# A change to a kernel

A Trainium2 kernel in raw Bass. Each change is traced through the code before it is run; then its result is given, and at the end why.

## The inputs

From the reference program:

~~~python
D_MODEL = 2048
BATCH = 1
SEQ = 256
DEPTH = 1
DEC_BATCH = 8
DEC_SEQ = 8
PAST_LEN = 2048
PAGE_SIZE = 128
MIX_W = D_MODEL
A_W = MIX_W // 2
A_HD = 64
A_HEADS = A_W // A_HD
W_LORA = 64
A_LORA = 64
G_LORA = 160
RWKV_PROJ = 3 * A_W + W_LORA + A_LORA + G_LORA
R_W = MIX_W - A_W
R_HEADS = 8
R_HD = R_W // R_HEADS
RET_PROJ = 4 * R_W
PROJ = RWKV_PROJ + RET_PROJ
RET_CHUNK = 128
N_GROUPS = 4
E_PER_GROUP = 8
N_EXPERTS = N_GROUPS * E_PER_GROUP
TOP_K = 2
D_EXPERT = D_MODEL // 4
MOE_BLOCK = 128
NORM_EPS = 1e-6
LNX_EPS = 64e-5
DECAY_SCALE = math.exp(-0.5)
kernel_name = 'hymba_rwkv7_retnet_hmoe_step'
_drawn_inputs = setup_inputs
def setup_inputs(seed: int = 0) -> dict:
    key = jax.random.key(seed)
    ks = jax.random.split(key, 32)
    nrm = lambda k, shape, s: jax.random.normal(k, shape, jnp.float32) * s
    L = DEPTH
    return {
        'x_prompt': nrm(ks[0], (BATCH, SEQ, D_MODEL), 1.0),
        'x_sample': nrm(ks[1], (DEC_BATCH, DEC_SEQ, D_MODEL), 1.0),
        'state_rwkv_shift': nrm(ks[2], (L, DEC_BATCH, RWKV_PROJ), 1.0),
        'state_rwkv_wkv': nrm(ks[3], (L, DEC_BATCH, A_HEADS, A_HD, A_HD), 0.5),
        'state_retention': nrm(ks[4], (L, DEC_BATCH, R_HEADS, R_HD, R_HD), 0.5),
        'norm_mix_g': 1.0 + nrm(ks[5], (L, D_MODEL), 0.05),
        'w_in': nrm(ks[6], (L, D_MODEL, PROJ), D_MODEL ** -0.5),
        'mu_shift': jax.random.uniform(ks[7], (L, RWKV_PROJ), jnp.float32),
        'decay_w0': nrm(ks[8], (L, A_W), 0.5),
        'decay_up': nrm(ks[9], (L, W_LORA, A_W), W_LORA ** -0.5),
        'iclr_a0': nrm(ks[10], (L, A_W), 0.3),
        'iclr_up': nrm(ks[11], (L, A_LORA, A_W), A_LORA ** -0.5),
        'gate_up': nrm(ks[12], (L, G_LORA, A_W), G_LORA ** -0.5),
        'k_k': 0.85 + nrm(ks[13], (L, A_W), 0.05),
        'k_a': 1.0 + nrm(ks[14], (L, A_W), 0.05),
        'r_k': nrm(ks[15], (L, A_HEADS, A_HD), 0.1),
        'lnx_g': 1.0 + nrm(ks[16], (L, A_W), 0.05),
        'lnx_b': nrm(ks[17], (L, A_W), 0.02),
        'w_out': nrm(ks[18], (L, MIX_W, D_MODEL), MIX_W ** -0.5),
        'norm_ffn_g': 1.0 + nrm(ks[19], (L, D_MODEL), 0.05),
        'router_coarse': nrm(ks[20], (L, D_MODEL, N_GROUPS), D_MODEL ** -0.5),
        'router_fine': nrm(ks[21], (L, N_GROUPS, D_MODEL, E_PER_GROUP), D_MODEL ** -0.5),
        'exp_w_gate': nrm(ks[22], (L, N_EXPERTS, D_MODEL, D_EXPERT), D_MODEL ** -0.5),
        'exp_w_up': nrm(ks[23], (L, N_EXPERTS, D_MODEL, D_EXPERT), D_MODEL ** -0.5),
        'exp_w_down': nrm(ks[24], (L, N_EXPERTS, D_EXPERT, D_MODEL), D_EXPERT ** -0.5),
        'norm_final_g': 1.0 + nrm(ks[25], (D_MODEL,), 0.05),
    }
def setup_inputs(seed=0):
    import zlib
    import numpy as np
    out = dict(_drawn_inputs(seed))
    spreads = {}
    factors = {'k_k': 3.02, 'lnx_b': 3.372}
    for name, (base, spread) in spreads.items():
        noise = np.random.default_rng([zlib.crc32(name.encode()), seed]).standard_normal(out[name].shape)
        drawn = base * np.exp(spread * noise) if base else spread * noise
        out[name] = __import__('jax').numpy.asarray(drawn.astype(out[name].dtype))
    for name, factor in factors.items():
        out[name] = (out[name] * factor).astype(out[name].dtype)
    return out
~~~

## The kernel

This version passes the check below. Parts that the changes do not touch are left out, as marked.

~~~python
from contextlib import ExitStack
import concourse.bass as bass
from concourse import mybir
F32 = mybir.dt.float32
ALU = mybir.AluOpType
ACT = mybir.ActivationFunctionType
AX_X = mybir.AxisListType.X
P = 128
D = 2048
KT = D // P
TP, NS, TS = 256, 8, 8
T = TP + NS * TS
PAST_LEN = 2048
PAIRS = 8
HD = 64
# ... lines 16 to 41 left out
NE, NG, EG = 32, 4, 8
F = 512
CAP = 32
ROUNDS = T // CAP
QUAD = 4
# ... lines 47 to 51 left out
TT_ = [(0, P), (P, P), (TP, NS * TS)]
# ... lines 53 to 74 left out
def build_program(nc, xT, win, w_out, params, lora_mu, shT, lora_w, gmix, cst, head_cst,
# ... lines 76 to 78 left out
    with ctx:
# ... lines 80 to 82 left out
        def sb(n):
            at = place[0]
            place[0] += n
            assert place[0] <= WORDS, place[0]
            return arena[:, at:at + n]
# ... lines 88 to 104 left out
        ident, hsum, rotm, m0T = kc(128), kc(128), kc(128), kc(128)
        ones = sbt(128)
# ... lines 107 to 109 left out
        tri = kc(128)
# ... lines 111 to 137 left out
        S, RH, SA = sb(P), sb(P), sb(P)
        RTs, RHs, SAs = sb(192), sb(P), sb(P)
        S0 = sb(NS * P).rearrange("p (s n) -> p s n", s=NS)
        SAx, Vx, So = (sb(NS * HD).rearrange("p (s n) -> p s n", s=NS) for _ in range(3))
# ... lines 142 to 148 left out
        R1, R2 = sb(P), sb(P)
        eps = sbt(2)
        gt = sb(T)
        Rs0 = sb(NS * P).rearrange("p (s n) -> p s n", s=NS)
        Vrx = sb(NS * P).rearrange("p (s n) -> p s n", s=NS)
        assert place[0] <= top[0], (place[0], top[0])
        place[0] = NSLOT_C * SLOT
        x1 = sb(3 * D).rearrange("p (t n) -> p t n", t=3)
# ... lines 157 to 173 stand in the diff
        lf, lf2, q8, oh1, oh2 = (sb(3 * EG).rearrange("p (t n) -> p t n", t=3) for _ in range(5))
        over, cmx = sb(ROUNDS - 1), sb(1)
        nround = ctx.enter_context(nc.sbuf_tensor("nround", [P, 1], mybir.dt.int32))
        x1T = acc.rearrange("p t n -> p (t n)")[:, 0:KT * T].rearrange("p (k n) -> p k n", k=KT)
        gfb = xg.rearrange("p k n -> p (k n)")
        assert place[0] <= top[0], (place[0], top[0])
        psum = {n: ctx.enter_context(nc.psum_tensor("ps_" + n, [P, 512], F32))
                for n in ["PJ0", "PJ1", *BANKS]}
        sems = {}
        def sem(name):
            if name not in sems:
                sems[name] = ctx.enter_context(nc.semaphore(name))
            return sems[name]
        bank_of = {s: (b, i) for b, names in BANKS.items() for i, s in enumerate(names)}
        for b in BANKS:
            sem("full_" + b), sem("free_" + b)
        def bank(step):
            return psum[bank_of[step][0]]
        def full(step):
            return sem("full_" + bank_of[step][0])
        def free(step):
            return sem("free_" + bank_of[step][0])
# ... lines 196 to 200 left out
        def wait_freed(e, step, p):
            e.wait_ge(free(step), nth(step, p))
# ... lines 203 to 205 left out
        first = lambda p: isinstance(p, int) and p == 0
        nproj = len(TILES)
        NL = 3
        def done(name):
            return sem("done_" + name)
# ... lines 211 to 215 left out
        used = sem("pieces_used")
        win_in = [sem(f"piece_in{s}") for s in range(NSLOT)]
        const_in, hT_in, sq_done, sq_used = sem("const_in"), [sem(f"hT_in{i}") for i in range(4)], sem("sq_done"), sem("sq_used")
        sum_done, hT_done = sem("sum_done"), sem("hT_done")
        zeroed, derived = sem("zeroed"), sem("derived")
        proj_free = sem("proj_free")
        lora_xm, lora_done = sem("lora_xm"), sem("lora_done")
        lora_in, s0_in, hc_in, rs0_in = sem("lora_in"), sem("s0_in"), sem("hc_in"), sem("rs0_in")
        out_done = {n: sem("out_" + n) for n in ["S", "So", "R2", "Rs0", "shift"]}
        xms = sem("xm_written")
        lmk = sem("level_masked")
        vchain, achain, pchain = sem("vector_chain"), sem("scalar_chain"), sem("pool_chain")
        N_TILE = {n: i for i, n in enumerate(TILES)}
# ... lines 229 to 244 left out
            return der[:, p, i:i + 1]
        wo_in, wo_used = [sem(f"wo_in{s}") for s in range(NSLOT_B)], sem("wo_used")
        ex_in, ex_used = [sem(f"expert_in{s}") for s in range(NSLOT_C)], sem("expert_used")
        x_in, x1T_done, tr_full, tr_free = [sem(f"x_in{i}") for i in range(4)], sem("x1T_done"), sem("transposed"), sem("x1_done")
# ... lines 249 to 260 stand in the diff
                self.half, self.k = 0, 0
            def base(self, half):
                self.half, self.k = half, 0
            def next(self):
# ... lines 265 to 270 left out
            def then_inc(self, semaphore, by):
                self.engine.nop().then_inc(semaphore, by)
                return self
        block = ctx.enter_context(nc.Block())
        @block.sync
        def _(sp):
# ... lines 277 to 280 left out
            sp.dma_start(gm, gmix).then_inc(sem("gain_in"), 16)
# ... lines 282 to 288 left out
            def load_lora(p):
                if not first(p):
# ... lines 291 to 300 left out
            def load_ret(p):
                if not first(p):
                    sp.wait_ge(out_done["Rs0"], 16 * p)
                    wait_done(sp, "ret", p - 1)
                sp.dma_start(hc, head_cst[p, :, :]).then_inc(hc_in, 16)
                sp.dma_start(Rs0[:, :, :], s0_ret[p, :, :, :]).then_inc(rs0_in, 16)
            def store_late(p):
                wait_freed(sp, "s3", p)
                for h in range(2):
                    sp.dma_start(o_pwkv[p, h, :, :], S[halves[h], h * HD:(h + 1) * HD]).then_inc(out_done["S"], 16)
                wait_done(sp, "r2", p)
                sp.dma_start(o_pret[p, :, :], R2).then_inc(out_done["R2"], 16)
                wait_done(sp, "u", p)
                sp.dma_start(o_sret[p, :, :, :], Rs0[:, :, :]).then_inc(out_done["Rs0"], 16)
# ... lines 315 to 317 left out
            def beside(q, late, more):
# ... lines 319 to 332 left out
                sp.dma_start(o_swkv[q, :, :, :], So[:, :, :]).then_inc(out_done["So"], 16)
# ... lines 334 to 355 left out
            wait_done(sp, "ret", PAIRS - 1)
            sp.wait_ge(out_done["S"], 32 * PAIRS)
            for n in ["So", "R2", "Rs0"]:
                sp.wait_ge(out_done[n], 16 * PAIRS)
# ... lines 360 to 366 stand in the diff
                for j in range(4):
                    for q in range(4):
                        sp.dma_start(gfp[32 * j:32 * j + 32, 4 * q:4 * q + 4],
                                     gffn.rearrange("(p k) (q j) -> j q p k", k=4, j=4)[j, q, :, :]).then_inc(sem("gains_in"), 16)
            def ex_piece(i, c, it):
# ... lines 372 to 374 left out
                if c < 8 * QUAD:
                    q, u = c // (2 * QUAD), c // QUAD % 2
                    w = (w_gate, w_up)[u]
                    src = w[QUAD * i + h, q * F:(q + 1) * F, :].rearrange("(p k) n -> p k n", k=4)
                    dst = dst.rearrange("p (k n) -> p k n", k=4)
                else:
                    k = c // QUAD - 8
                    src = w_down[QUAD * i + h, k * P:(k + 1) * P, :]
                sp.dma_start(dst, src).then_inc(ex_in[s], 16)
# ... lines 384 to 400 left out
            sp.wait_ge(named["routed"], 1)
# ... lines 402 to 411 left out
            for t, (t0, nt) in enumerate(TT_):
                sp.wait_ge(named["fin_done"], t + 1)
                sp.dma_start(o_y[t0:t0 + nt, :], acc[0:nt, t, :]).then_inc(out_y, 16)
            sp.wait_ge(out_y, 48)
            sp.wait_ge(out_done["S"], 32 * PAIRS)
            for n in ["So", "R2", "Rs0"]:
                sp.wait_ge(out_done[n], 16 * PAIRS)
            sp.wait_ge(out_done["shift"], 16)
        @block.tensor
        def _(pe):
# ... lines 422 to 424 left out
            pe.wait_ge(sem("ones_set"), 1)
            for kt in range(KT):
                pe.wait_ge(sq_done, kt + 1)
                mm(psum["YB"][:, 0:T], ones, (t1, t2)[kt % 2], start=kt == 0, stop=kt == KT - 1).then_inc(sq_used, 1)
            for j in range(NL):
# ... lines 430 to 433 left out
                for kt in range(KT):
                    if j == 0:
                        pe.wait_ge(hT_done, kt + 1)
# ... lines 437 to 447 left out
            def step(p, s):
# ... lines 449 to 476 left out
                elif s in ("tv", "tb", "tk"):
                    src = {"tv": Vd, "tb": Bd, "tk": Kd_}[s]
# ... lines 479 to 577 left out
                elif s in ("tkk", "tvv"):
# ... lines 579 to 582 left out
                    src = rr["kr" if s == "tkk" else "vr"]
                    nc.tensor.transpose(b[:, 0:P], src[:, 0:P], ident)
                    nc.tensor.transpose(b[:, P:2 * P], src[:, P:2 * P], ident)
                    nc.tensor.transpose(b[:, 2 * P:3 * P], src[:, 2 * P:3 * P], ident).then_inc(full(s), 1)
# ... lines 587 to 594 left out
                elif s == "oo":
# ... lines 596 to 600 left out
                    for i in range(NS):
                        cc = slice(TP + i * TS, TP + (i + 1) * TS)
                        last = mm(b[:, cc], Rs0[:, i, :], qd[:, cc], start=False, stop=i == NS - 1)
# ... lines 604 to 606 left out
                elif s == "ms":
                    mm(b[:, 0:T], ones, rr["kr"][:, 0:T], start=True, stop=True).then_inc(full(s), 1)
# ... lines 609 to 625 left out
            def transposes(m):
                pe.wait_ge(x1T_done, m + 1)
                if m % 4 == 0 and m > 0:
                    pe.wait_ge(tr_free, m // 4)
                for t, (t0, nt) in enumerate(TT_):
# ... lines 631 to 636 stand in the diff
            for m in range(KT):
                s = m % NSLOT_B
                if m == 0:
                    pe.wait_ge(proj_free, NTILE)
                elif m >= 2:
                    pe.wait_ge(x1T_done, m - 1)
                pe.wait_ge(wo_in[s], 16 * (m // NSLOT_B + 1))
                w = arena[:, s * SLOT:(s + 1) * SLOT].rearrange("p (k n) -> p k n", k=KT)
                for i, kt in enumerate(KORD):
                    if m == 0 and i == 0:
                        wait_done(pe, "y", PAIRS - 2)
                        wait_done(pe, "ret", PAIRS - 2)
                    if m == 0 and kt == 7:
                        wait_done(pe, "y", PAIRS - 1)
                        wait_done(pe, "ret", PAIRS - 1)
                    last = mm(pj(m)[:, 0:T], w[:, i, :], yT[:, kt, :], start=i == 0, stop=i == KT - 1)
# ... lines 653 to 676 stand in the diff
                    pe.wait_ge(x_free[b], k)
                return b
            def gather(q, pick):
                b = claim()
                for k in range(4):
                    kt = 4 * q + k
                    for t, (t0, nt) in enumerate(TT_):
                        last = mm(XB[b][:, k * P:(k + 1) * P], x1[0:nt, t, kt * P:(kt + 1) * P], pick[0:nt, t, :], start=t == 0, stop=t == 2)
                last.then_inc(x_full[b], 1)
            def combine(n):
                for t, (t0, nt) in enumerate(TT_):
                    b = claim()
                    mm(XB[b][0:nt, :], gT[:, t0:t0 + nt], yp[:, n * F:(n + 1) * F], start=True, stop=True).then_inc(x_full[b], 1)
# ... lines 690 to 693 left out
            def experts(it, opening, more, before, again):
                if opening:
                    pe.wait_ge(named["sel_done"], it + 1)
                if again:
                    pe.wait_ge(named["gu_free"], it)
                for q in range(4):
# ... lines 700 to 702 left out
                    for u in range(2):
                        w = [piece_in(2 * QUAD * q + QUAD * u + h, it).rearrange("p (k n) -> p k n", k=4) for h in range(QUAD)]
                        for k in range(4):
                            kt = 4 * q + k
                            for h in range(QUAD):
                                last = mm((GB, UB)[u][h * CAP:(h + 1) * CAP, :], xg[:, kt, h * CAP:(h + 1) * CAP], w[h][:, k, :],
# ... lines 709 to 720 left out
                pe.wait_ge(named["h_done"], it + 1)
                b = claim()
                for k in range(4):
                    last = nc.tensor.transpose(XB[b][:, k * P:(k + 1) * P], hh[:, k * P:(k + 1) * P], ident)
# ... lines 725 to 727 left out
                for t, (t0, nt) in enumerate(TT_):
                    last = nc.tensor.transpose(XB[b][:, t0:t0 + nt], selg[0:nt, t, :], ident[0:nt, 0:nt])
                last.then_inc(x_full[b], 1)
                pe.wait_ge(named["hhT_done"], it + 1)
                if again:
                    pe.wait_ge(named["d_free"], it)
                for k in range(4):
                    w = [piece_in(8 * QUAD + QUAD * k + h, it) for h in range(QUAD)]
                    for n in range(NB):
                        for h in range(QUAD):
                            last = mm(DB[n][h * CAP:(h + 1) * CAP, :], hhT[:, k, h * CAP:(h + 1) * CAP], w[h][:, n * F:(n + 1) * F],
# ... lines 739 to 741 left out
            def round_of_experts(rd):
                half, at = EQ * XUSES // 2 * rd, EQ * rd
                use.base(half)
                experts(at, True, True, False, not first(rd))
                with pe.Fori(1, EQ - 1) as i:
                    use.base(half + XUSES // 2 * i - 4)
                    experts(at + i, False, True, True, True)
                use.base(half + XUSES // 2 * (EQ - 1) - 4)
                experts(at + EQ - 1, False, False, True, True)
                pe.wait_ge(named["d_free"], at + EQ)
# ... lines 752 to 759 stand in the diff
                    round_of_experts(rd)
                pe.nop()
            with pe.Else():
                pe.nop()
        @block.scalar
        def _(act):
            n = [0, 0]
            def A(*args, **kw):
                ins = nc.scalar.activation(*args, **kw)
                n[1] += 1
                ins.then_inc(achain, 1)
                act.wait_ge(achain, n[0] + n[1])
                return Over(act)
            act.wait_ge(sem("ones_set"), 1)
            for kt in range(KT):
                act.wait_ge(hT_in[kt // 4], 16)
                if kt >= 2:
                    act.wait_ge(sq_used, kt - 1)
                A((t1, t2)[kt % 2], hT[:, kt, :], ACT.Square).then_inc(sq_done, 1)
            act.wait_ge(sq_used, KT)
            A(bsv, psum["YB"][:, 0:T], ACT.Sqrt, bias=eps[:, 0:1], scale=1.0 / D).then_inc(sem("rms_root"), 1)
            lraw = [raw["r"], raw["k"], raw["v"]]
            def evacuate(src, dst, shift, m, freed):
                d = dst[0:m, 1 + TP:RW].rearrange("p (s n) -> p s n", s=NS)
                A(d[:, :, 0:1].rearrange("p s n -> p (s n)"), shift, ACT.Copy)
                A(dst[0:m, 1:1 + TP], src[0:m, 0:TP], ACT.Copy)
                A(d[:, :, 1:1 + TS], src[0:m, TP:T].rearrange("p (s n) -> p s n", s=NS), ACT.Copy).then_inc(freed, 1)
            act.wait_ge(const_in, 16 * 4)
            for j in range(NL):
                m = P if j < 2 else 32
                act.wait_ge(used, j + 1)
                evacuate(psum["PJ%d" % (j % 2)], lraw[j], sh[0:m, 24 + j, :], m, proj_free)
# ... lines 792 to 797 left out
            A(lg2[0:32, :], xm["v"][0:32, :], ACT.Tanh, scale=0.5).then_inc(sem("lora_tanh"), 1)
            def proj(p, name):
# ... lines 800 to 808 left out
                else:
# ... lines 810 to 813 left out
                    if name == "kr":
                        A(rr[name][:, 0:T], bankp[:, 0:T], ACT.Copy, scale=float(P) ** -0.5).then_inc(proj_free, 1)
                    else:
                        A(rr[name][:, 0:T], bankp[:, 0:T], ACT.Copy).then_inc(proj_free, 1)
            def step(p, s):
# ... lines 819 to 825 left out
                elif s == "ss":
                    act.wait_ge(xms, 3 * p + 1)
                    A(t2, xm["k"], ACT.Square, scale=scol(p, "k_k")).then_inc(done("kk2"), 1)
                    wait_freed(act, s, p)
                    A(rs, rs, ACT.Sqrt).then_inc(done("rs"), 1)
# ... lines 831 to 836 left out
                elif s == "gg":
                    wait_filled(act, s, p)
                    wait_done_before(act, "y", p)
                    A(gg, bank(s)[:, 0:T], ACT.Copy).then_inc(free(s), 1)
# ... lines 841 to 845 left out
                elif s in ("tv", "tb", "tk"):
                    wait_filled(act, s, p)
                    A(tok[:, ("tv", "tb", "tk").index(s), :, :], bank(s)[:, :].rearrange("p (c n) -> p c n", c=NC), ACT.Copy).then_inc(free(s), 1)
                elif s == "ts":
                    wait_filled(act, s, p)
                    wait_done_before(act, "vx", p)
                    A(tokS[:, :, :], bank(s)[:, 0:384].rearrange("p (c n) -> p c n", c=3), ACT.Copy).then_inc(free(s), 1)
                elif s[0] == "z":
                    wait_filled(act, s, p)
                    if s[1] == "s":
                        A(Z[:, NC, :], bank(s)[:, 0:P], ACT.Copy).then_inc(free(s), 1)
                    else:
                        A(Z[:, 0:NC, :], bank(s)[:, :].rearrange("p (c n) -> p c n", c=NC), ACT.Copy).then_inc(free(s), 1)
                    if s == "z5":
                        A(wcs, e1[:, 0:TP].rearrange("p (c n) -> p c n", c=NC)[:, :, C - 1:C].rearrange("p c n -> p (c n)"), ACT.Copy)
                elif s in ("s0", "s1", "s2", "s3"):
                    c = int(s[1])
                    wait_filled(act, s, p)
                    if c == 0 and not first(p):
                        act.wait_ge(out_done["S"], 32 * p)
                    A(S, bank(s)[:, 0:P], ACT.Copy, scale=wc(c)).then_inc(free(s), 1)
                elif s == "rs0":
                    wait_filled(act, s, p)
                    A(RTs, bank(s)[:, 0:192], ACT.Copy).then_inc(free(s), 1)
                elif s == "va":
                    wait_filled(act, s, p)
                    A(yq, bank(s)[:, 0:T], ACT.Sqrt, bias=eps[:, 1:2], scale=1.0 / HD).then_inc(free(s), 1)
                elif s == "ms":
                    wait_filled(act, s, p)
                    A(rtmp, bank(s)[:, 0:T], ACT.Sqrt, bias=eps[:, 0:1], scale=1.0 / P).then_inc(free(s), 1)
                elif s == "mu":
                    wait_done(act, "ydev", p)
                    A(yq, y, ACT.Square).then_inc(done("ysq"), 1)
                elif s == "tkk":
# ... lines 880 to 882 left out
                    A(kdt[:, 2 * P:3 * P], bank(s)[:, 2 * P:3 * P], ACT.Copy, scale=hcol[:, 1:2]).then_inc(free(s), 1)
                elif s == "tvv":
                    wait_filled(act, s, p)
                    wait_done_before(act, "vrx", p)
                    A(vrt, bank(s)[:, 0:3 * P], ACT.Copy).then_inc(free(s), 1)
                    wait_done_before(act, "ret", p)
                    A(gt, rr["g"], ACT.Tanh, scale=0.5).then_inc(done("gt"), 1)
                elif s == "rt1":
                    wait_filled(act, s, p)
                    wait_done_before(act, "r2", p)
                    A(R1, bank(s)[:, 0:P], ACT.Copy).then_inc(free(s), 1)
                elif s == "oo":
                    wait_filled(act, s, p)
                    A(rr["q"], bank(s)[:, 0:T], ACT.Copy)
                    A(rr["kr"][:, 0:T], bank(s)[:, 0:T], ACT.Square).then_inc(free(s), 1)
# ... lines 898 to 914 left out
            n[0], n[1] = n0 + (PAIRS - 1) * sum(ACHAIN) + ACHAIN[1], 0
            for g in range(4):
                act.wait_ge(tr_full, g + 1)
                for t, (t0, nt) in enumerate(TT_):
# ... lines 919 to 933 stand in the diff
                return b
            def experts(it, opening, more, before, again):
                if again:
                    act.wait_ge(named["h_done"], it)
                act.wait_ge(ex_used, PIECES * it + 8 * QUAD)
                A(th, GB[:, :], ACT.Tanh, scale=0.5).then_inc(named["tanh_done"], 1)
                use.k += 4 * opening + 4 * more + 12 * before
                b = arrived()
                A(hhT[:, :, :], XB[b][:, :].rearrange("p (k n) -> p k n", k=4), ACT.Copy).then_inc(named["hhT_done"], 1).then_inc(x_free[b], 1)
                b = arrived()
                A(gT, XB[b][:, 0:T], ACT.Copy).then_inc(named["gT_done"], 1).then_inc(x_free[b], 1)
                act.wait_ge(ex_used, PIECES * (it + 1))
                for m in range(NB):
                    last = A(yp[:, m * F:(m + 1) * F], DB[m][:, :], ACT.Copy)
                last.then_inc(named["d_free"], 1)
            def round_of_experts(rd, at_op):
                half, at = EQ * XUSES // 2 * rd, EQ * rd
                n[0], n[1] = at_op, 0
                use.base(half)
                experts(at, True, True, False, not first(rd))
                each = n[1]
                with act.Fori(1, EQ - 1) as i:
                    n[0], n[1] = at_op + each * i, 0
                    use.base(half + XUSES // 2 * i - 4)
                    experts(at + i, False, True, True, True)
                n[0], n[1] = at_op + each * (EQ - 1), 0
# ... lines 960 to 969 stand in the diff
                act.nop()
            with act.Else():
                act.nop()
            n[0], n[1] = base + per * r, 0
            act.wait_ge(named["acc_done"], 1)
            for t, (t0, nt) in enumerate(TT_):
                A(yp[0:nt, :], acc[0:nt, t, :], ACT.Square, accum_out=ss[0:nt, t:t + 1])
            A(rstd, ss, ACT.Sqrt, bias=eps[:, 0:1], scale=1.0 / D).then_inc(named["fin_root"], 1)
        @block.vector
        def _(dve):
# ... lines 980 to 989 left out
            TT, TSC, STT, CP = (chained(f) for f in (v.tensor_tensor, v.tensor_scalar, v.scalar_tensor_tensor, v.tensor_copy))
            SCAN, RECIP, FILL, RED = (chained(f) for f in (v.tensor_tensor_scan, v.reciprocal, v.memset, v.tensor_reduce))
            SHUF = chained(v.stream_shuffle)
            swapped = [i ^ 1 for i in range(32)]
            FILL(eps[:, 0:1], NORM_EPS)
            FILL(eps[:, 1:2], LNX_EPS)
            FILL(ones, 1.0).then_inc(sem("ones_set"), 1)
            for r_ in ("r", "k", "v"):
                FILL(raw[r_][:, 0:1], 0.0)
            FILL(sh_out, 0.0)
            FILL(AR, 0.0)
# ... lines 1001 to 1007 left out
            FILL(S0, 0.0).then_inc(zeroed, 1)
            dve.wait_ge(sem("gain_in"), 16)
            dve.wait_ge(sem("rms_root"), 1)
            RECIP(bsv, bsv)
            for kt in range(KT):
                STT(hT[:, kt, :], hT[:, kt, :], gm[:, kt:kt + 1], bsv, ALU.mult, ALU.mult).then_inc(hT_done, 1)
# ... lines 1014 to 1037 left out
            dve.wait_ge(sem("lora_tanh"), 1)
            TSC(lg1, lg1, 0.5, 0.5, ALU.mult, ALU.add)
            TSC(lg2[0:32, :], lg2[0:32, :], 0.5, 0.5, ALU.mult, ALU.add).then_inc(lora_done, 1)
# ... lines 1041 to 1054 left out
            def step(p, s):
                if s == "ss":
                    wait_filled(dve, s, p)
                    TSC(rs, bank(s)[:, 0:T], 1e-24, None, ALU.max).then_inc(free(s), 1)
                elif s == "pc":
# ... lines 1060 to 1062 left out
                    TT(c0, c1, t1, ALU.subtract).then_inc(done("cum"), 1)
# ... lines 1064 to 1089 left out
                elif s == "lp":
# ... lines 1091 to 1093 left out
                    TT(L[:, 0:NC, :], bank(s)[:, :].rearrange("p (c n) -> p c n", c=NC), lmask[0][:, None, :].broadcast_to([P, NC, P]), ALU.mult).then_inc(free(s), 1)
                elif s == "ls":
# ... lines 1096 to 1099 left out
                    TT(V[:, :, :], V[:, :, :], ident[:, None, :].broadcast_to([P, NCH, P]), ALU.add).then_inc(done("inv0v"), 1)
# ... lines 1101 to 1109 left out
                elif s in ("z2", "z3", "z4", "z5"):
                    du = "du%d" % (int(s[1]) - 1)
                    wait_filled(dve, du, p)
                    CP(U[:, 0:NC, :], bank(du)[:, :].rearrange("p (c n) -> p c n", c=NC)).then_inc(free(du), 1)
                elif s in ("r0", "r1", "r2", "r3"):
                    wait_filled(dve, s, p)
                    CP(RH, bank(s)[:, 0:P]).then_inc(free(s), 1)
                elif s in ("a0", "a1", "a2", "a3"):
                    wait_filled(dve, s, p)
                    CP(SA, bank(s)[:, 0:P]).then_inc(free(s), 1)
                elif s == "rs1":
                    wait_filled(dve, s, p)
                    CP(RHs, bank(s)[:, 0:P]).then_inc(free(s), 1)
                elif s == "as":
                    wait_filled(dve, s, p)
                    CP(SAs, bank(s)[:, 0:P]).then_inc(free(s), 1)
# ... lines 1126 to 1130 left out
                elif s == "us":
                    wait_filled(dve, s, p)
                    if not first(p):
                        dve.wait_ge(out_done["So"], 16 * p)
# ... lines 1135 to 1138 left out
                    TT(So[:, :, :], So[:, :, :], w, ALU.mult).then_inc(free(s), 1)
                    dve.wait_ge(free(s), nth(s, p))
                    dve.nop().then_inc(done("so"), 1)
                elif s == "mu":
                    wait_filled(dve, "y", p)
                    CP(y[:, 0:TP], psum["YB"][:, 0:TP])
                    TT(y[:, TP:T], psum["YB"][:, TP:T], RTs[:, P:192], ALU.add).then_inc(free("y"), 1)
# ... lines 1146 to 1157 left out
                elif s in ("rq", "rk"):
# ... lines 1159 to 1161 left out
                    dve.nop().then_inc(sem("rotary_begun"), 1)
# ... lines 1163 to 1175 left out
                elif s == "rt2":
                    wait_filled(dve, s, p)
                    if not first(p):
                        dve.wait_ge(out_done["R2"], 16 * p)
                    STT(R2, R1, hcol[:, 2:3], bank(s)[:, 0:P], ALU.mult, ALU.add).then_inc(free(s), 1)
# ... lines 1181 to 1189 left out
                elif s in ("u1", "u2"):
                    i = int(s[1]) - 1
                    wait_filled(dve, s, p)
                    x = Rs0[:, 4 * i:4 * i + 4, :]
# ... lines 1194 to 1208 left out
                n[0], n[1] = n0 + (p - 1) * sum(VCHAIN), 0
                pair(p, True, True)
                assert n[1] == sum(VCHAIN), n[1]
            n[0], n[1] = n0 + (PAIRS - 1) * sum(VCHAIN), 0
# ... lines 1213 to 1234 stand in the diff
                TT(tmp[:, :, :], x, wide(top, k), ALU.is_equal)
                TT(tmp[:, :, :], tmp[:, :, :], iodesc[:, None, EG - k:EG].broadcast_to([P, 3, k]), ALU.mult)
                RED(cm, tmp[:, :, :], AX_X, ALU.max)
                TT(out[:, :, :], tmp[:, :, :], wide(cm, k), ALU.is_equal)
            coarse = lg[:, :, 0:NG]
            RED(m1, coarse, AX_X, ALU.max)
# ... lines 1241 to 1260 stand in the diff
            dve.wait_ge(named["e2_done"], 1)
            TSC(ga, e2, 1.0, None, ALU.add)
            RECIP(ga, ga)
            TT(ga, ga, pg, ALU.mult)
            TT(gb, ga, e2, ALU.mult)
# ... lines 1266 to 1285 stand in the diff
                b, k = use.next()
                dve.wait_ge(x_full[b], k + 1)
                return b
            def picked(out, i):
                o4 = out[:, :, :].rearrange("p t (e n) -> p t e n", e=QUAD)
                TT(o4, sc[:, :, bass.ds(QUAD * i, QUAD)][:, :, :, None].broadcast_to([P, 3, QUAD, CAP]),
                   slot_no[:, None, None, :].broadcast_to([P, 3, QUAD, CAP]), ALU.is_equal)
                return o4
            def select(out, i):
                picked(out, i)
                TT(out[:, :, :], out[:, :, :], wide(rstd, P), ALU.mult).then_inc(named["sel_done"], 1)
            def gathered(q):
                b = arrived()
                TT(xg[:, 4 * q:4 * q + 4, :], XB[b][:, :].rearrange("p (k n) -> p k n", k=4),
                   gfp[:, 4 * q:4 * q + 4, None].broadcast_to([P, 4, P]), ALU.mult).then_inc(x_free[b], 1).then_inc(named["xg_done"], 1)
            def combined(m):
                for t, (t0, nt) in enumerate(TT_):
                    b = arrived()
                    a_ = acc[0:nt, t, m * F:(m + 1) * F]
                    TT(a_, a_, XB[b][0:nt, :], ALU.add).then_inc(x_free[b], 1)
            def experts(i, it, opening, more, before, again):
                if again:
                    dve.wait_ge(named["gT_done"], it)
                o4 = picked(selg, i)
                TT(o4, o4, gate[:, :, bass.ds(QUAD * i, QUAD)][:, :, :, None].broadcast_to([P, 3, QUAD, CAP]), ALU.mult).then_inc(named["selg_done"], 1)
# ... lines 1311 to 1319 left out
                dve.wait_ge(named["tanh_done"], it + 1)
                if again:
                    dve.wait_ge(named["hhT_done"], it)
                TSC(th, th, 0.5, 0.5, ALU.mult, ALU.add)
# ... lines 1324 to 1329 stand in the diff
                use.base(half)
# ... lines 1331 to 1336 stand in the diff
                with dve.Fori(1, EQ - 1) as i:
                    n[0], n[1] = at_op + k0 + ECHAIN * (i - 1), 0
                    use.base(half + XUSES // 2 * i - 4)
                    experts(i, at + i, False, True, True, True)
                    assert n[1] == ECHAIN, n[1]
                n[0], n[1] = at_op + k0 + ECHAIN * (EQ - 2), 0
                use.base(half + XUSES // 2 * (EQ - 1) - 4)
                experts(EQ - 1, at + EQ - 1, False, False, True, True)
# ... lines 1345 to 1354 stand in the diff
                dve.nop()
            with dve.Else():
                dve.nop()
            n[0], n[1] = base + once + again * (r - 1), 0
            dve.nop().then_inc(named["acc_done"], 1)
            dve.wait_ge(named["fin_root"], 1)
            RECIP(rstd, rstd)
            dve.wait_ge(gfin_in, 16)
            for t, (t0, nt) in enumerate(TT_):
                STT(acc[0:nt, t, :], acc[0:nt, t, :], rstd[0:nt, t:t + 1], gfb[0:nt, :], ALU.mult, ALU.mult).then_inc(named["fin_done"], 1)
        @block.gpsimd
        def _(pool):
            n = [0, 0]
            def TT(*args):
                ins = nc.gpsimd.tensor_tensor(*args)
                n[1] += 1
                ins.then_inc(pchain, 1)
                pool.wait_ge(pchain, n[0] + n[1])
                return Over(pool)
            pool.wait_ge(zeroed, 1)
            pool.wait_ge(const_in, 16 * 4)
            def step(p, s):
                if s == "ls":
                    wait_freed(pool, "lp", p)
                    wait_freed(pool, "ls", p)
                    TT(Lm[:, 1, :, :], L[:, :, :], lvl[1][:, None, :].broadcast_to([P, NCH, P]), ALU.mult).then_inc(lmk, 1)
                    TT(U[:, :, :], L[:, :, :], lvl[0][:, None, :].broadcast_to([P, NCH, P]), ALU.mult)
                    TT(U[:, :, :], U[:, :, :], ident[:, None, :].broadcast_to([P, NCH, P]), ALU.add).then_inc(done("inv0u"), 1)
                    TT(Lm[:, 0, :, :], L[:, :, :], lvl[2][:, None, :].broadcast_to([P, NCH, P]), ALU.mult).then_inc(lmk, 1)
                elif s in ("ds1", "ds2", "d3"):
# ... lines 1385 to 1388 left out
                    TT(Lm[:, k % 2, 0:NC, :], L[:, 0:NC, :], lvl[k][:, None, :].broadcast_to([P, NC, P]), ALU.mult).then_inc(lmk, 1)
                elif s == "ts":
                    wait_freed(pool, s, p)
                    wait_before_us(pool, p)
                    for h in range(2):
                        last = TT(Vx[halves[h], :, :], tokS[halves[h], 0, None, h * HD:(h + 1) * HD].broadcast_to([HD, NS, HD]),
                                               seqm[halves[h], :, None].broadcast_to([HD, NS, HD]), ALU.mult)
                    last.then_inc(done("vx"), 1)
                elif s == "tvv":
                    wait_freed(pool, s, p)
                    TT(Vrx[:, :, :], vrt[:, None, 2 * P:3 * P].broadcast_to([P, NS, P]),
                                    seqm[:, :, None].broadcast_to([P, NS, P]), ALU.mult).then_inc(done("vrx"), 1)
            def wait_before_us(e, p):
                if not first(p):
                    wait_filled(e, "us", p - 1)
# ... lines 1404 to 1411 left out
                pair(p, True, True)
                assert n[1] == sum(PCHAIN), n[1]
            n[0], n[1] = PCHAIN[0] + (PAIRS - 1) * sum(PCHAIN), 0
            pair(PAIRS, False, True)
# ... lines 1416 to 1427 stand in the diff
    i = np.arange(P)
    hd, t = i // HD, i % HD
    same = hd[:, None] == hd[None, :]
    rot = np.zeros((P, P), f)
# ... lines 1432 to 1439 left out
    (g0, l0), (g1, l1) = gram(C), gram(TS)
# ... lines 1441 to 1445 left out
    tri = (i[:, None] < i[None, :]).astype(f)
    tok = np.arange(T)
    start = np.where(tok < TP, tok % C == 0, (tok - TP) % TS == 0)
    scan = np.broadcast_to(1.0 - start.astype(f), (P, T))
# ... lines 1450 to 1454 left out
    cst = np.concatenate([np.eye(P), same, rot, lv[0].T, g0, g1, l0, l1, *lv, tri, scan, cos, sin, seqm], 1)
    lg = np.log1p(-(2.0 ** (-5.0 - np.arange(PAIRS))))
# ... lines 1457 to 1476 left out
    A = PAIRS * P
# ... lines 1478 to 1532 left out
~~~

## The check

Each version is built for the chip and then run in the instruction-level simulator with its race detector on. The run must end, and the outputs must be finite and agree with the reference within bounds. A version can fail by a data race, a semaphore race, a deadlock, NaN or inf, wrong values, a read of memory that it has not written, or a refusal by the build. The simulator fills memory that was never written with NaN and refuses most reads of bytes that still belong to an earlier tile.

## Change 1, to the kernel above

~~~diff
--- before.py
+++ after.py
@@ -157,17 +157,20 @@
         acc = sb(3 * D).rearrange("p (t n) -> p t n", t=3)
         xg = sb(KT * P).rearrange("p (k n) -> p k n", k=KT)
         yp = sb(D)
-        hh, th = sb(F), sb(F)
+        hth = sb(2 * F)
+        hh, th = hth[:, 0:F], hth[:, F:2 * F]
+        rg = hth.rearrange("p (k n) -> p k n", k=KT)
         hhT = sb(F).rearrange("p (k n) -> p k n", k=4)
         sel, selg = (sb(3 * P).rearrange("p (t n) -> p t n", t=3) for _ in range(2))
         sel0 = yp[:, 0:3 * P].rearrange("p (t n) -> p t n", t=3)
         gT = sb(T)
-        rg = sb(KT * 36).rearrange("p (k n) -> p k n", k=KT)
+        fold = sb(36)
         gf, gfp = sb(KT), sb(KT)
         rc = sb(EG + CAP + 3 + ROUNDS - 1)
         iodesc, slot_no, valid = rc[:, 0:EG], rc[:, EG:EG + CAP], rc[:, EG + CAP:EG + CAP + 3]
         caps = rc[:, EG + CAP + 3:]
         lg = sb(3 * 36).rearrange("p (t n) -> p t n", t=3)
+        ss4 = sb(12).rearrange("p (t g) -> p t g", t=3)
         ss, rstd, cm, csum, pg, m1, m2, e2, ga, gb = (sb(3) for _ in range(10))
         q4, goh, fine4 = (sb(3 * NG).rearrange("p (t n) -> p t n", t=3) for _ in range(3))
         asg, gate, sc = (sb(3 * NE).rearrange("p (t n) -> p t n", t=3) for _ in range(3))
@@ -249,12 +252,13 @@
         r_in, gfin_in, out_y = sem("router_in"), sem("gfin_in"), sem("out_y")
         x_full, x_free = [sem("x_full0"), sem("x_full1")], [sem("x_free0"), sem("x_free1")]
         named = {n: sem(n) for n in ["lgT_full", "lgT_out", "ss_zero", "root_done", "rg_done", "lg_full", "cmax_done", "cexp_done", "dm_done",
-                                     "e2_done", "asg_done", "rank_full", "routed", "acc_init", "gu_free", "tanh_done", "h_done",
+                                     "e2_done", "asg_done", "rank_full", "total_full", "squared", "ss_done", "routed", "acc_init", "gu_free", "tanh_done", "h_done",
                                      "hhT_done", "gT_done", "d_free", "xg_done", "sel_done", "selg_done", "acc_done",
                                      "fin_root", "fin_done"]}
         OB = [psum["C0"], psum["C1"], psum["C2"]]
         XB = [psum["PJ0"], psum["PJ1"]]
         GB, UB = psum["C0"], psum["C1"]
+        LB = psum["SB"]
         DB = [psum["C2"], psum["SB"], psum["YB"], psum["RT"]]
         class Use:
             def __init__(self):
@@ -360,7 +364,8 @@
             sp.wait_ge(out_done["shift"], 16)
             for i in range(4):
                 sp.dma_start(x1T[:, 4 * i:4 * i + 4, :], xT[:, 4 * i:4 * i + 4, :]).then_inc(x_in[i], 16)
-            sp.dma_start(rg[:, :, :], router).then_inc(r_in, 16)
+            sp.wait_ge(sem("rg_zero"), 1)
+            sp.dma_start(rg[:, :, 0:36], router).then_inc(r_in, 16)
             sp.dma_start(gf, gffn).then_inc(r_in, 16)
             sp.dma_start(rc, rcst).then_inc(r_in, 16)
             with nc.allow_non_contiguous_dma(reason="gains in the order of the weight rows"):
@@ -631,6 +636,15 @@
                     last = nc.tensor.transpose(OB[t][0:nt, (m % 4) * P:(m % 4 + 1) * P], x1T[:, m, t0:t0 + nt], ident)
                 if m % 4 == 3:
                     last.then_inc(tr_full, 1)
+            def logits(g):
+                if g == 0:
+                    pe.wait_ge(named["rg_done"], 1)
+                for k in range(4 * g, 4 * g + 4):
+                    h = k % 2
+                    last = mm(LB[64 * h:64 * h + 64, 0:T], rg[:, k, :], x1T[:, k, :], start=k < 2, stop=k >= KT - 2)
+                if g == 3:
+                    last.then_inc(named["lgT_full"], 1)
+            wait_freed(pe, "us", PAIRS - 1)
             wait_freed(pe, "u2", PAIRS - 1)
             wait_freed(pe, "va", PAIRS - 1)
             wait_freed(pe, "a3", PAIRS - 1)
@@ -653,24 +667,24 @@
                 last.then_inc(wo_used, 1)
                 if m > 0:
                     transposes(m - 1)
+                if m % 4 == 1 and m > 4:
+                    logits(m // 4 - 1)
             transposes(KT - 1)
+            logits(3)
             use = Use()
-            pe.wait_ge(named["rg_done"], 1)
-            pe.wait_ge(tr_free, 4)
-            for kt in range(KT):
-                last = mm(UB[0:36, 0:T], rg[:, kt, :], x1T[:, kt, :], start=kt == 0, stop=kt == KT - 1)
-            last.then_inc(named["lgT_full"], 1)
             pe.wait_ge(named["lgT_out"], 1)
             for t, (t0, nt) in enumerate(TT_):
-                last = nc.tensor.transpose(GB[0:nt, t * 64:t * 64 + 36], gT[0:36, t0:t0 + nt], ident[0:36, 0:36])
+                last = mm(LB[0:nt, t * 64:t * 64 + 36], gT[:, t0:t0 + nt], fold, start=True, stop=True)
             last.then_inc(named["lg_full"], 1)
+            pe.wait_ge(tr_free, 4)
             pe.wait_ge(named["asg_done"], 1)
             for t in range(3):
                 for u in range(t + 1):
-                    mm(UB[:, t * NE:(t + 1) * NE], tri if u == t else ones, asg[:, u, :], start=u == 0, stop=u == t)
+                    last = mm(UB[:, t * NE:(t + 1) * NE], tri if u == t else ones, asg[:, u, :], start=u == 0, stop=u == t)
+            last.then_inc(named["rank_full"], 1)
             for u in range(3):
                 last = mm(UB[:, 3 * NE:4 * NE], ones, asg[:, u, :], start=u == 0, stop=u == 2)
-            last.then_inc(named["rank_full"], 1)
+            last.then_inc(named["total_full"], 1)
             def claim():
                 b, k = use.next()
                 if not first(k):
@@ -752,8 +766,8 @@
                 pe.wait_ge(named["gT_done"], at + EQ)
                 for n in range(NB):
                     combine(n)
+            round_of_experts(0)
             pe.wait_ge(named["routed"], 1)
-            round_of_experts(0)
             r = pe.value_load(nround[0:1, 0:1], min_val=1, max_val=ROUNDS)
             with pe.If(r > 1):
                 with pe.Fori(1, r) as rd:
@@ -919,15 +933,24 @@
                     last = A(x1[0:nt, t, g * F:(g + 1) * F].rearrange("n (k p) -> n p k", k=4),
                              OB[t][0:nt, :].rearrange("n (p k) -> n p k", k=4), ACT.Copy)
                 last.then_inc(tr_free, 1)
+                if g == 0:
+                    act.wait_ge(named["ss_zero"], 1)
+                for t, (t0, nt) in enumerate(TT_):
+                    last = A(yp[0:nt, 0:F], x1[0:nt, t, g * F:(g + 1) * F], ACT.Square, accum_out=ss4[0:nt, t, g:g + 1])
+                if g == 2:
+                    A(rstd[:, 0:1], eps[:, 0:1], ACT.Sqrt)
+            last.then_inc(named["squared"], 1)
             use = Use()
-            act.wait_ge(named["ss_zero"], 1)
-            for t, (t0, nt) in enumerate(TT_):
-                A(yp[0:nt, :], x1[0:nt, t, :], ACT.Square, accum_out=ss[0:nt, t:t + 1])
+            act.wait_ge(named["ss_done"], 1)
             A(rstd, ss, ACT.Sqrt, bias=eps[:, 0:1], scale=1.0 / D).then_inc(named["root_done"], 1)
             act.wait_ge(named["cmax_done"], 1)
             A(q4[:, :, :], q4[:, :, :], ACT.Exp).then_inc(named["cexp_done"], 1)
             act.wait_ge(named["dm_done"], 1)
             A(e2, e2, ACT.Exp).then_inc(named["e2_done"], 1)
+            for t, (t0, nt) in enumerate(TT_):
+                last = A(acc[0:nt, t, :].rearrange("n (q p k) -> n q p k", q=4, k=4),
+                         x1[0:nt, t, :].rearrange("n (q k p) -> n q p k", q=4, k=4), ACT.Copy)
+            last.then_inc(named["acc_init"], 1)
             def arrived():
                 b, k = use.next()
                 act.wait_ge(x_full[b], k + 1)
@@ -960,10 +983,10 @@
                 use.base(half + XUSES // 2 * (EQ - 1) - 4)
                 experts(at + EQ - 1, False, False, True, True)
                 return each * EQ
+            base = n[0] + n[1]
+            per = round_of_experts(0, base)
             act.wait_ge(named["routed"], 1)
             r = act.value_load(nround[0:1, 0:1], min_val=1, max_val=ROUNDS)
-            base = n[0] + n[1]
-            per = round_of_experts(0, base)
             with act.If(r > 1):
                 with act.Fori(1, r) as rd:
                     round_of_experts(rd, base + per * rd)
@@ -1213,22 +1236,30 @@
             pair(PAIRS, False, True)
             assert n[1] == VCHAIN[1], n[1]
             n[0], n[1] = n0 + (PAIRS - 1) * sum(VCHAIN) + VCHAIN[1], 0
+            dve.wait_ge(out_done["S"], 32 * PAIRS)
+            for n_ in ["So", "R2", "Rs0"]:
+                dve.wait_ge(out_done[n_], 16 * PAIRS)
+            FILL(hth, 0.0).then_inc(sem("rg_zero"), 1)
+            FILL(ss4, 0.0).then_inc(named["ss_zero"], 1)
+            FILL(lg, 0.0)
             for m in range(KT):
                 dve.wait_ge(x_in[m // 4], 16)
                 dve.wait_ge(wo_used, m + 1)
                 TT(x1T[:, m, :], x1T[:, m, :], psum["PJ%d" % (m % 2)][:, 0:T], ALU.add).then_inc(x1T_done, 1)
                 if m == 4:
-                    FILL(ss, 0.0).then_inc(named["ss_zero"], 1)
-                    FILL(lg, 0.0)
+                    TT(fold, ident[:, 0:36], ident[:, 64:100], ALU.add)
                     dve.wait_ge(r_in, 48)
-                    TT(rg[:, :, :], rg[:, :, :], gf[:, :, None].broadcast_to([P, KT, 36]), ALU.mult).then_inc(named["rg_done"], 1)
+                    TT(rg[:, :, 0:36], rg[:, :, 0:36], gf[:, :, None].broadcast_to([P, KT, 36]), ALU.mult).then_inc(named["rg_done"], 1)
+                    TSC(slot_no, slot_no, 1.0, None, ALU.add)
+            dve.wait_ge(named["lgT_full"], 1)
+            CP(gT, LB[:, 0:T]).then_inc(named["lgT_out"], 1)
+            dve.wait_ge(named["squared"], 1)
+            RED(ss, ss4[:, :, :], AX_X, ALU.add).then_inc(named["ss_done"], 1)
             dve.wait_ge(named["root_done"], 1)
             RECIP(rstd, rstd)
-            dve.wait_ge(named["lgT_full"], 1)
-            CP(gT[0:36, :], UB[0:36, 0:T]).then_inc(named["lgT_out"], 1)
             dve.wait_ge(named["lg_full"], 1)
             for t, (t0, nt) in enumerate(TT_):
-                TSC(lg[0:nt, t, :], GB[0:nt, t * 64:t * 64 + 36], rstd[0:nt, t:t + 1], None, ALU.mult)
+                TSC(lg[0:nt, t, :], LB[0:nt, t * 64:t * 64 + 36], rstd[0:nt, t:t + 1], None, ALU.mult)
             def wide(x, k):
                 return x[:, :, None].broadcast_to([P, 3, k])
             def pick(out, x, top, k, tmp):
@@ -1241,20 +1272,19 @@
             TT(q4[:, :, :], coarse, wide(m1, NG), ALU.subtract).then_inc(named["cmax_done"], 1)
             pick(goh, coarse, m1, NG, fine4)
             TT(goh[:, :, :], goh[:, :, :], wide(valid, NG), ALU.mult)
-            for gi in range(NG):
-                src = lg[:, :, NG + gi * EG:NG + (gi + 1) * EG]
-                g1 = goh[:, :, gi:gi + 1].broadcast_to([P, 3, EG])
-                if gi == 0:
-                    TT(lf[:, :, :], src, g1, ALU.mult)
-                else:
-                    TT(q8[:, :, :], src, g1, ALU.mult)
-                    TT(lf[:, :, :], lf[:, :, :], q8[:, :, :], ALU.add)
+            fine = lg[:, :, NG:36].rearrange("p t (g e) -> p t g e", g=NG)
+            by_group = lambda x: x[:, :, :].rearrange("p t (g e) -> p t g e", g=NG)
+            group = goh[:, :, :, None].broadcast_to([P, 3, NG, EG])
+            TT(by_group(asg), fine, group, ALU.mult)
+            RED(lf[:, :, :], asg[:, :, :].rearrange("p t (g e) -> p t e g", g=NG), AX_X, ALU.add)
             RED(m1, lf[:, :, :], AX_X, ALU.max)
             pick(oh1, lf[:, :, :], m1, EG, q8)
             STT(lf2[:, :, :], oh1[:, :, :], -BIG, lf[:, :, :], ALU.mult, ALU.add)
             RED(m2, lf2[:, :, :], AX_X, ALU.max)
+            TT(e2, m2, m1, ALU.subtract).then_inc(named["dm_done"], 1)
             pick(oh2, lf2[:, :, :], m2, EG, q8)
-            TT(e2, m2, m1, ALU.subtract).then_inc(named["dm_done"], 1)
+            TT(lf2[:, :, :], oh1[:, :, :], oh2[:, :, :], ALU.add)
+            TT(by_group(asg), lf2[:, :, None, :].broadcast_to([P, 3, NG, EG]), group, ALU.mult).then_inc(named["asg_done"], 1)
             dve.wait_ge(named["cexp_done"], 1)
             RED(csum, q4[:, :, :], AX_X, ALU.add)
             RECIP(pg, csum)
@@ -1266,20 +1296,9 @@
             TT(lf[:, :, :], oh1[:, :, :], wide(ga, EG), ALU.mult)
             TT(q8[:, :, :], oh2[:, :, :], wide(gb, EG), ALU.mult)
             TT(lf[:, :, :], lf[:, :, :], q8[:, :, :], ALU.add)
-            TT(oh1[:, :, :], oh1[:, :, :], oh2[:, :, :], ALU.add)
-            for gi in range(NG):
-                g1 = goh[:, :, gi:gi + 1].broadcast_to([P, 3, EG])
-                TT(asg[:, :, gi * EG:(gi + 1) * EG], oh1[:, :, :], g1, ALU.mult)
-            last = [TT(gate[:, :, gi * EG:(gi + 1) * EG], lf[:, :, :], goh[:, :, gi:gi + 1].broadcast_to([P, 3, EG]), ALU.mult)
-                    for gi in range(NG)]
-            last[-1].then_inc(named["asg_done"], 1)
+            TT(by_group(gate), lf[:, :, None, :].broadcast_to([P, 3, NG, EG]), group, ALU.mult)
             dve.wait_ge(named["rank_full"], 1)
             STT(sc[:, :, :], UB[:, 0:3 * NE].rearrange("p (t n) -> p t n", t=3), 1.0, asg[:, :, :], ALU.add, ALU.mult)
-            TSC(sc[:, :, :], sc[:, :, :], -1.0, None, ALU.add)
-            RED(cmx, UB[:, 3 * NE:4 * NE], AX_X, ALU.max)
-            TT(over, cmx.broadcast_to([P, ROUNDS - 1]), caps, ALU.is_gt)
-            RED(cmx, over, AX_X, ALU.add)
-            TSC(nround[:, :], cmx, 1.0, None, ALU.add).then_inc(named["routed"], 1)
             dve.wait_ge(sem("gains_in"), 256)
             use = Use()
             def arrived():
@@ -1324,6 +1343,12 @@
                 TT(th, th, GB[:, :], ALU.mult)
                 TT(hh, th, UB[:, :], ALU.mult).then_inc(named["h_done"], 1).then_inc(named["gu_free"], 1)
                 use.k += 2
+            def rounds_needed():
+                dve.wait_ge(named["total_full"], 1)
+                RED(cmx, UB[:, 3 * NE:4 * NE], AX_X, ALU.max)
+                TT(over, cmx.broadcast_to([P, ROUNDS - 1]), caps, ALU.is_gt)
+                RED(cmx, over, AX_X, ALU.add)
+                TSC(nround[:, :], cmx, 1.0, None, ALU.add).then_inc(named["routed"], 1)
             def round_of_experts(rd, at_op):
                 half, at = EQ * XUSES // 2 * rd, EQ * rd
                 n[0], n[1] = at_op, 0
@@ -1331,6 +1356,8 @@
                 if not first(rd):
                     TSC(sc[:, :, :], sc[:, :, :], -float(CAP), None, ALU.add)
                 select(sel0, 0)
+                if first(rd):
+                    rounds_needed()
                 experts(0, at, True, True, False, not first(rd))
                 k0 = n[1]
                 dve.wait_ge(named["acc_init"], 1)
@@ -1345,10 +1372,10 @@
                 for m in range(NB):
                     combined(m)
                 return k0 + ECHAIN * (EQ - 2) + n[1]
-            r = dve.value_load(nround[0:1, 0:1], min_val=1, max_val=ROUNDS)
             base = n[0] + n[1]
             once = round_of_experts(0, base)
-            again = once + 1
+            again = once + 1 - 4
+            r = dve.value_load(nround[0:1, 0:1], min_val=1, max_val=ROUNDS)
             with dve.If(r > 1):
                 with dve.Fori(1, r) as rd:
                     assert round_of_experts(rd, base + once + again * (rd - 1)) == again
@@ -1416,12 +1443,6 @@
             pool.wait_ge(xms, 3 * PAIRS)
             pool.wait_ge(lora_xm, 3)
             pool.dma_start(o_shift, sh_out[:, :, :]).then_inc(out_done["shift"], 16)
-            pool.wait_ge(tr_free, 4)
-            pool.wait_ge(named["lg_full"], 1)
-            for t, (t0, nt) in enumerate(TT_):
-                last = nc.gpsimd.tensor_copy(acc[0:nt, t, :].rearrange("n (q p k) -> n q p k", q=4, k=4),
-                                             x1[0:nt, t, :].rearrange("n (q k p) -> n q p k", q=4, k=4))
-            last.then_inc(named["acc_init"], 1)
 def constants():
     import numpy as np
     f = np.float32
~~~

### Trace

1. Hunks in order.
 - Layout: `hh`, `th` and `rg` share `hth` (1024 words). `rg` becomes [P,16,64]; `fold` (36) and `ss4` (12) are new.
 - Names: `total_full`, `squared`, `ss_done`, and `LB = psum["SB"]`.
 - SP: waits for `rg_zero`; the router DMA fills `rg[:, :, 0:36]`.
 - PE: `logits(g)` runs inside the w_out loop into `LB`. The fold matmul replaces the transposes, `tr_free` 4 is awaited later, and `rank_full` is split from `total_full`. Round 0 precedes the `routed` wait.
 - ACT: squares per column group into `ss4`, a dummy Sqrt, the `acc` initialisation, and round 0 before `routed`.
 - DVE: early fills, `fold`, `slot_no + 1`, grouped 4-D routing operations, `rounds_needed`, and a new chain count.
 - Pool: the `acc` copy is removed.

2. Space: `rg` gives back 576 words, while `fold` and `ss4` take 48. Usage falls by 528 words.

3. Are the padded router columns defined? `FILL(hth, 0.0)` precedes `rg_zero`, which precedes the DMA of columns 0 to 35. The gain multiply also touches only 0:36, so columns 36 to 63 stay zero. The router, `gf` and `rc` DMAs give 48 on `r_in`, as awaited.

4. Is the early fill safe against pair-phase bytes? DVE first waits for S at 32*PAIRS and for So, R2 and Rs0 at 16*PAIRS. The SP wait for shift has no DVE twin, and the allocation line of `sh_out` is left out. The exact overlay under `hth` cannot be formed, so the printed lines show no overlap.

5. Logit loop: m=5 runs g=0 (k 0..3), m=9 runs g=1, m=13 runs g=2, and `logits(3)` follows `transposes(15)`. At m=5 `transposes(4)` has awaited `x1T_done` 5. `rg_done` comes from DVE's m=4 trip, which needs `wo_used` 5, already given. No cycle appears. At the end `x1T_done` 16 covers k=15.

6. Do the two halves of `LB` destroy each other's sums? k=0 starts partitions 0:64 and k=1 starts 64:128. The Trainium skill's PSUM page confines the clear to the quadrants written, so both sums survive. All 128 rows are written before `CP(gT, LB[:, 0:T])`. `fold` has ones at rows j and 64+j, so `gT.T @ fold` adds the even-k and odd-k sums. It is written in DVE's m=4 trip, before `lgT_out`.

7. Bank SB before logits: PE waits for "us", "u2", "va" and "a3", and `rg_done` also follows DVE's whole pair phase. The BANKS table is left out. The fold results overwrite `LB` only after `lgT_out`, and the later DB use of SB follows `sel_done`, which is after the `lg` reads.

8. Sum of squares: `ss4` is zeroed before `ss_zero`, and ACT writes 12 entries. `squared` follows g=3, then `RED` gives [P,3] and `ss_done`. Rows 64 and up of t=2 stay zero, harmless under eps. The dummy Sqrt writes `rstd[:, 0:1]`, overwritten later by ACT itself. ACT's scratch `yp[:, 0:F]` is ordered before DVE's `sel0` by `root_done`.

9. The removed Pool block took waits on `tr_free` 4 and `lg_full` with it. ACT's replacement write of `acc` destroys `x1T`. ACT wrote x1 itself, each operation chained. It has passed `dm_done`, which DVE gives only after `lg_full`, after every PE read of `x1T`. The DVE wait on `acc_init` remains. Source and destination are [nt,4,128,4], four dimensions with the partition.

10. Routing: `asg` first holds fine times group, reduced over g to `lf` [P,3,8]; one group is nonzero, so values match the old sum. It is then rewritten with `lf2 = oh1 + oh2` per group before `asg_done`. `lf2` was last read by `pick(oh2, ...)`, and later code leaves `asg` unwritten. `dm_done` moves earlier and DVE still waits for `e2_done`. Old `sc` subtracted 1; now `slot_no` is raised by 1, and unassigned 0 matches none of 1..32, nor does it after subtracting 32.

11. The split on UB. PE runs six rank matmuls into `UB[:, 0:96]`, then `last.then_inc(named["rank_full"], 1)`. Next, with no wait, come three matmuls into `UB[:, 3 * NE:4 * NE]`, then `total_full`. DVE does `dve.wait_ge(named["rank_full"], 1)` and `STT(sc..., UB[:, 0:3 * NE]...)`.
 What orders that read against the three total matmuls? `total_full` is awaited only in `rounds_needed()`, after this STT and after `select(sel0, 0)`. PE awaits nothing from DVE between the two increments. So none of the printed lines does.
 Columns 0:96 and 96:128 are disjoint bytes, but both lie in the C1 bank on all four quadrants. The Trainium skill's PSUM page makes a TensorE write and a VectorE read of one bank and quadrant collide even at disjoint columns, and asks for a guard per bank. The old code gave `rank_full` after the last total matmul, which closed this.

12. Does timing hide it? Between `asg_done` and the `rank_full` wait DVE runs the softmax, gate and e2 chain. PE may well finish nine small matmuls meanwhile, so an actual overlap is not certain. That is luck of speed, not an order.

13. Can expert matmuls overwrite UB before the totals are read? `sel_done` precedes `rounds_needed`, so gathers into PJ0 and PJ1 may start. The UB matmuls need `xg`, written by `gathered` inside `experts(0, ...)`, after `rounds_needed` in DVE order. The PE wait in lines 700 to 702 is left out, but `xg_done` is the semaphore for it.

14. Chain counts: `rounds_needed` has RED, TT, RED and TSC, four operations in round 0 only. Later rounds add one TSC, so `again = once + 1 - 4` holds. The final base plus once plus again*(r-1) agrees. ACT's `base` moves with no operation between.

15. Deadlock through `routed`: DVE gives it after `total_full`, which needs only `asg_done` and the freed banks. SP, PE, ACT and DVE load `nround` after it. No cycle.

16. Weighing: most new accesses close. The one fault with no closing line is step 11, an unordered PE write and DVE read in bank C1. It is met before any expert work. A detector that compares only bytes, or only real overlap in time, could let it through; one that holds PSUM to bank order would stop here. The forecast is a bank conflict on `UB` between the total matmuls and the `sc` read, with real doubt left over how it is judged.

Verdict before the run: it fails with a data race (chance of passing: 46 in 100).

### Result

The version failed with a data race.

~~~text
PsumBankConflict: PSUM bank conflict (core 0): DVE READ(ps_C1) and the earlier PE WRITE(ps_C1) both use PSUM bank 3, partitions 0-31, and nothing orders them: the earlier instruction is PE instruction #2676 and engine DVE is only synchronized with PE instructions through #2673.
Prior Instruction I-2511 :  PE Matmult out=[dt.float32@ps_C1_set+96:[[512, 128], [1, 32]]] in=[dt.float32@arena_set+43954:[[53200, 128], [1, 32]], dt.float32@arena_set+44936:[[53200, 128], [1, 128]]] start_tensor_calc=False stop_tensor_calc=True tile_size=(128, 128) tile_position=(0, 0)  update:S[total_full]++1
Current Instruction I-7267 : DVE TensorScalarPtr wait:S[rank_full]>=1 out=[dt.float32@arena_set+44082:[[53200, 128], [1, 96]]] in=[dt.float32@ps_C1_set:[[512, 128], [1, 96]], 1, dt.float32@arena_set+43890:[[53200, 128], [1, 96]]] op0=AluOpType.add reverse0=False op1=AluOpType.mult reverse1=False apply_transpose=False is_tensor_scalar_addr=False is_scalar_tensor_tensor=True is_tensor_tensor_scan=False negate_second_output=False  update:S[vector_chain]++1
~~~

## Trying a fix

Step 11 found this. PE instruction #2676, the third matmul into `ps_C1_set+96`, carries `total_full`; DVE's `rank_full` wait orders PE only through #2673, the sixth rank matmul. Moving the totals to another free bank lets the `sc` read keep its early start.

~~~diff
--- before.py
+++ after.py
@@ -684,5 +684,5 @@
             last.then_inc(named["rank_full"], 1)
             for u in range(3):
-                last = mm(UB[:, 3 * NE:4 * NE], ones, asg[:, u, :], start=u == 0, stop=u == 2)
+                last = mm(GB[:, 3 * NE:4 * NE], ones, asg[:, u, :], start=u == 0, stop=u == 2)
             last.then_inc(named["total_full"], 1)
             def claim():
@@ -1346,5 +1346,5 @@
             def rounds_needed():
                 dve.wait_ge(named["total_full"], 1)
-                RED(cmx, UB[:, 3 * NE:4 * NE], AX_X, ALU.max)
+                RED(cmx, GB[:, 3 * NE:4 * NE], AX_X, ALU.max)
                 TT(over, cmx.broadcast_to([P, ROUNDS - 1]), caps, ALU.is_gt)
                 RED(cmx, over, AX_X, ALU.add)
~~~

The totals now go to C0, which `tr_free` 4 has freed, so after `rank_full` PE writes no C1 until the experts. The reduction reads C0 after `total_full`. Expert writes to C0 need `xg`, made after `rounds_needed` in DVE order; their wait likely stands in the lines left out. Counts and space do not change. The main risk is a later fault that the first one hid. Chance of passing: 86 in 100.

The patched version passed the check.

The run confirms that C0 can take the totals; the patched version was not run on a chip. The patch cures the fault: the `sc` read of C1 still waits only for `rank_full`, and the reduction of C0 follows `total_full`. It gives up no part of the change, and no other place showed the same slip. The try marks its remark on the `xg` wait as resting on left-out lines.

## Why change 1 failed

The deciding rule is in the Trainium skill's PSUM page: accesses by two engines to one bank and quadrant need an order, even on disjoint columns. Before the change `rank_full` came with the last total matmul, so one wait covered both groups.

A chip can be harmed: by that page an overlap in time raises `PSUM_COLLISION` and can corrupt the read. Whether the two would overlap there is not run.

The trace in hindsight. The deciding step is 11, and it holds. The result settles the doubt in steps 12 and 16: the checker goes by bank and missing order, not by shared bytes.

Step 4 rested on an unseen allocation of `sh_out`, step 7 on the unseen BANKS table, and step 13 partly on the unseen PE wait. The patched version leans on that same PE wait, now for C0 as well, and its run reported no fault there. Step 15 named an SP load of `nround` that is not printed; only its `routed` wait is.

To carry over. When one completion increment over several PSUM matmuls is split in two, check that the reader of the first part is ordered against the later matmuls by bank and quadrant, not only by columns.
